# A change to a kernel

A Trainium2 kernel in raw Bass. Each change is traced through the code before it is run; then its result is given, and at the end why.

## The inputs

From the reference program:

~~~python
D_MODEL = 1024
BATCH = 1
SEQ = 256
DEPTH = 1
CONV_DIM = 512
CONV_WIDTH = 31
GLA_HEADS = 4
GLA_DK = 128
GLA_DV = 256
GLA_LOWRANK = 16
GLA_TAU = 16.0
GLA_CHUNK = 64
QK_DIM = GLA_HEADS * GLA_DK
V_DIM = GLA_HEADS * GLA_DV
N_BRANCH = 2
N_GROUPS = 4
EXPERTS_PER_GROUP = 8
N_EXPERTS = N_GROUPS * EXPERTS_PER_GROUP
TOP_K = 2
D_EXPERT = 512
EPS = 1e-6
N_MOD = 6
IN_SIZES = (2 * CONV_DIM, QK_DIM, QK_DIM, V_DIM, V_DIM, GLA_LOWRANK, N_BRANCH * D_MODEL)
IN_DIM = 2 * CONV_DIM + 2 * QK_DIM + 2 * V_DIM + GLA_LOWRANK + N_BRANCH * D_MODEL
ATTN_GROUPS = ((128, 1), (512, 4), (2048, 16))
N_ATTN_GROUPS = len(ATTN_GROUPS)
HEADS_PER_GROUP = 6
ATTN_HEADS = N_ATTN_GROUPS * HEADS_PER_GROUP
HEAD_DIM = 64
ATTN_WIDTH = ATTN_HEADS * HEAD_DIM
ATTN_OUT_WIDTH = HEADS_PER_GROUP * HEAD_DIM
REL_BUCKETS = 32
REL_MAX_DISTANCE = 2048
POOL_WINDOWS = (2, 4, 8, 16)
POOL_WIDTH = D_MODEL
POOL_GROUP = POOL_WIDTH // len(POOL_WINDOWS)
SSD_INNER = D_MODEL
SSD_HEAD_DIM = 64
def setup_inputs(seed=0):
    out = dict(first_inputs(seed))
    for name, value in second_inputs(seed + 1).items():
        if name != "x":
            out[name + "_2"] = value
    return out
def setup_inputs(seed=0):
    import zlib
    import numpy as np
    out = dict(_drawn_inputs(seed))
    spreads = {}
    factors = {'g_norm1': 3.339,
     'b_dw': 8.0,
     'g_conv_ln': 6.402,
     'b_conv_ln': 8.0,
     'b_conv_pw': 8.0,
     'b_a2': 8.0,
     'g_gla_norm': 6.684,
     'g_norm2': 2.878,
     'b_router_g': 8.0,
     'b_router_e': 8.0,
     'rel_bias_2': 7.733,
     'ln1_g_2': 3.582,
     'b_gate_2': 8.0,
     'ssd_conv_b_2': 4.74,
     'ssd_norm_w_2': 6.52,
     'ln2_g_2': 4.694,
     'ffn_conv_b_2': 4.837,
     'final_g_2': 25.873,
     'ssd_d_2': 49.206}
    for name, (base, spread) in spreads.items():
        noise = np.random.default_rng([zlib.crc32(name.encode()), seed]).standard_normal(out[name].shape)
        drawn = base * np.exp(spread * noise) if base else spread * noise
        out[name] = __import__('jax').numpy.asarray(drawn.astype(out[name].dtype))
    for name, factor in factors.items():
        out[name] = (out[name] * factor).astype(out[name].dtype)
    return out
~~~

## The kernel

This version passes the check below. Parts that the changes do not touch are left out, as marked.

~~~python
from contextlib import ExitStack
import concourse.bass as bass
from concourse import mybir
import numpy as np
F32 = mybir.dt.float32
F32R = mybir.dt.float32r
U32 = mybir.dt.uint32
ALU = mybir.AluOpType
ACT = mybir.ActivationFunctionType
AX = mybir.AxisListType.X
P = 128
S = 256
# ... lines 13 to 16 left out
SLOT = 2048
# ... lines 18 to 22 left out
IN1 = dict(a=0, gt=512, q=1024, k=1536, v=2048, r=3072, a1=4096, gates=4112)
# ... lines 24 to 42 left out
NCONST1 = spans(CONSTS1[:2])[1]
def constants():
# ... lines 45 to 67 left out
    oh = np.zeros((33, 3, 384))
    for g, (w, dil) in enumerate(((128, 1), (512, 4), (2048, 16))):
        ok = (dist >= 0) & (dist <= w) & (dist % dil == 0)
        oh[bucket[ok], g, np.arange(384)[ok]] = 1.0
# ... lines 72 to 78 left out
        self.eng, self.at, self.region, self.used = eng, at, region, False
        self.key = (eng, region)
class Landed:
    def __init__(self, sem, value):
        self.sem, self.value = sem, value
def build(nc, T, out, scratch, dbg=None):
# ... lines 85 to 93 left out
    def op(eng, fn, *waits, sem=None):
        tok = Tok(eng, len(queue[eng]), region[0])
        queue[eng].append((fn, list(flat(waits)), tok, sem))
        return tok
# ... lines 98 to 103 left out
    def end():
        lasts = [queue[e][-1][2] for e in ("tensor", "vector", "scalar", "sync")]
        landed = {}
        for fn, _, tok, sem in queue["sync"]:
            if tok.region and sem is not None:
                landed[sem] = landed.get(sem, 0) + 16
# ... lines 110 to 114 left out
    with ctx:
        sem_n = [0]
        def new_sem(name):
            sem_n[0] += 1
            return ctx.enter_context(nc.semaphore(f"{name}{sem_n[0]}"))
        ARENA = 40870
        FINE = 12288
        arena = ctx.enter_context(nc.sbuf_tensor("arena", [P, ARENA], F32))
        phase = [ExitStack()]
        def upper(name, dtype):
            phase[0].close()
            phase[0] = ExitStack()
            return phase[0].enter_context(nc.sbuf_tensor(name, [P, FINE], dtype))
# ... lines 128 to 130 left out
        done = {(e, g): new_sem("done_" + e) for e in engines for g in range(2)}
        top = [0]
        def buf(n, shape=None, at=None):
            if at is None:
                at = top[0]
                top[0] += n
            assert at + n <= ARENA, (at, n)
            v = arena[:, at:at + n]
            if shape is not None:
                names = "abcd"[:len(shape)]
                v = v.rearrange(f"p ({' '.join(names)}) -> p {' '.join(names)}", **dict(zip(names, shape)))
            return v
        def view(ap, *shape):
            names = "abcd"[:len(shape)]
            return ap.rearrange(f"p ({' '.join(names)}) -> p {' '.join(names)}", **dict(zip(names, shape)))
        def mm(o, l, r, start, stop, *w, skip=False):
            return op("tensor", lambda e: e.matmul(o, l, r, start=start, stop=stop, skip_group_check=skip), *w)
        def tp(o, i, idn, *w):
            return op("tensor", lambda e: e.transpose(o, i, idn), *w)
        def act(o, i, f, *w, bias=0.0, scale=1.0, accum=None):
            if accum is not None:
                return op("scalar", lambda e: e.activation(o, i, f, bias=bias, scale=scale, accum_out=accum), *w)
            return op("scalar", lambda e: e.activation(o, i, f, bias=bias, scale=scale), *w)
        def tt(o, a, b, f, *w, eng="vector"):
            return op(eng, lambda e: e.tensor_tensor(o, a, b, f), *w)
        def ts(o, a, s1, f1, s2, f2, *w, eng="vector"):
            if f2 is None:
                return op(eng, lambda e: e.tensor_scalar(o, a, s1, None, f1), *w)
            return op(eng, lambda e: e.tensor_scalar(o, a, s1, s2, f1, f2), *w)
        def stt(o, a, s, b, f1, f2, *w):
            return op("vector", lambda e: e.scalar_tensor_tensor(out=o, in0=a, scalar=s, in1=b, op0=f1, op1=f2), *w)
# ... lines 162 to 165 left out
        def fill(o, v, *w, eng="gpsimd"):
            return op(eng, lambda e: e.memset(o, v), *w)
        def dma(o, i, *w, eng="sync"):
            s = new_sem("d")
            op(eng, lambda e: e.dma_start(o, i), *w, sem=s)
            return Landed(s, 16)
        def run(gen, n):
            for _ in range(n):
                next(gen, None)
        def finish(gen):
            for _ in gen:
                pass
        ring = [buf(SLOT) for _ in range(NS)]
        ring_sem = [new_sem("ring") for _ in range(NS)]
# ... lines 180 to 182 left out
        def load(src, kt, n):
# ... lines 184 to 186 left out
            op("sync", lambda e: e.dma_start(dst, src), ring_free[s], sem=ring_sem[s])
            ring_use[s] += 1
            return dst, Landed(ring_sem[s], 16 * ring_use[s]), s
# ... lines 190 to 206 left out
        t_x = dma(xT, T["x"].rearrange("o (t p) d -> p (o t) d", p=P))
# ... lines 208 to 210 left out
        t_cols = dma(cols, T["cols"])
# ... lines 212 to 218 left out
        ident, ones, u128, before = (const(n) for n in ("ident", "ones", "u128", "before"))
# ... lines 220 to 222 left out
        rtab, wa2 = col("rtab", 0, 18), col("w_a2", 0, 512)
# ... lines 224 to 232 left out
        rstd = buf(256)
        aacc = buf(1024, (2, 512))
        base = top[0]
        sq = view(xT.rearrange("p a b -> p (a b)"), 8, 256)
        def project(wget, kts, rhs, m_list, evac, *deps):
            last = None
            for j0 in range(0, len(m_list), 2):
# ... lines 240 to 246 left out
                yield last
        def pieces(w, c0, n, rhs, evac, *deps, chunk=256):
            m0 = 0
            for c in range(0, n, chunk):
                k = min(chunk, n - c)
                slot, landed, s = wcols(w, c0 + c, k)
                for last in project(lambda m, kt, slot=slot, m0=m0: (slot[:, kt, (m - m0) * P:(m - m0) * P + P], landed),
                                    w.shape[0] // P, rhs, list(range(m0, m0 + k // P)), evac, *deps):
                    ring_free[s] = last
                    yield
                m0 += k // P
        def project_cols(*a, **k):
            finish(pieces(*a, **k))
# ... lines 260 to 267 left out
        def split(hi, lo, src, low, *w):
            t = act(hi, src, ACT.Copy, *w)
            return [t, tt(lo, src, hi.bitcast(F32), ALU.subtract, t, eng=low)]
        def split_x(src, k0, n, toks, at=0, low="vector"):
            for g in range(0, n, 4):
                m = min(4, n - g)
                t = split(fine["xh"][:, at + g:at + g + m, :], fine["xl"][:, at + g:at + g + m, :],
                          src[:, k0 + g:k0 + g + m, :], low, toks, xs_free)
                xs_tok[at + g:at + g + m] = [t] * m
        def split_w(slot, k0, kn, n, landed, low):
# ... lines 278 to 280 left out
            t = split(hi, lo, slot[:, k0:k0 + kn, :].rearrange("p a b -> p (a b)"), low, landed, w_free[i])
            return view(hi, kn, n), view(lo, kn, n), t, i
        def flush(left=0):
            while len(pending) > left:
                pending.pop(0)()
        def defer(f):
            pending.append(f)
            flush(NU - 1)
        def mm3(o, wh, wl, at, k, tok, first, final, free, rows=None):
            xh, xl = fine["xh"], fine["xl"]
            last = None
            for i, (w, x) in enumerate(((wh, xh), (wh, xl), (wl, xh))):
                l, r = (w[at], x[:, k, :]) if rows is None else (x[:, k, rows], w[at])
                last = mm(o, l, r, first and i == 0, final and i == 2, free, tok, xs_tok[k], skip=True)
            return last
        def pieces3(w, c0, n, evac, low=("vector",), pair=None):
            for ci, c in enumerate(range(0, n, 256)):
                width = min(256, n - c)
                slot, landed, s = wcols(w, c0 + c, width)
                bank_of = {}
                ts_ = []
                for k0 in range(0, KT, 4):
                    wh, wl, tok, wi = split_w(slot, k0, 4, width, landed, low[ci % len(low)])
                    ts_.append(tok)
                    def products(k0=k0, m0=c // P, nm=width // P, wh=wh, wl=wl, tok=tok, wi=wi, bank_of=bank_of):
                        if k0 == 0:
                            bank_of[0] = take()
                            bank_held.add(bank_of[0][0])
                        b, bank, free = bank_of[0]
                        for j in range(nm):
                            for k in range(4):
                                last = mm3(bank[:, j * 256:j * 256 + 256], wh, wl,
                                           (slice(None), k, slice(j * P, j * P + P)), k0 + k,
                                           tok, k0 + k + j == 0, k0 + k == KT - 1, free)
                        w_free[wi] = xs_free[0] = last
                        if k0:
                            bank_held.discard(b)
                        if k0 and pair is not None:
                            bank_free[b] = pair(m0, view(bank[:, :], 2, 256), last)
                        elif k0:
                            bank_free[b] = [evac(m0 + j, bank[:, j * 256:j * 256 + 256], last) for j in range(nm)]
                    defer(products)
                ring_free[s] = ts_
                yield
        def rows3(w, c0, n, evac, low=("vector",)):
            for ci, c in enumerate(range(0, n, 256)):
                slot, landed, s = wcols(w, c0 + c, 256)
                bank_of = {}
                ts_ = []
                for k0 in range(0, KT, 4):
                    wh, wl, tok, wi = split_w(slot, k0, 4, 256, landed, low[ci % len(low)])
                    ts_.append(tok)
                    def products(k0=k0, c=c, wh=wh, wl=wl, tok=tok, wi=wi, bank_of=bank_of):
                        if k0 == 0:
                            bank_of[0] = take()
                            bank_held.add(bank_of[0][0])
                        b, bank, free = bank_of[0]
                        for tc in range(2):
                            for k in range(4):
                                last = mm3(bank[:, tc * 256:tc * 256 + 256], wh, wl, (slice(None), k, slice(0, 256)),
                                           k0 + k, tok, k0 + k + tc == 0, k0 + k == KT - 1, free,
                                           rows=slice(tc * P, tc * P + P))
# ... lines 343 to 348 left out
                yield
        fine_memory("fine1")
        t_h = []
        for tc in range(2):
            for g in range(2):
                b, bank, free = take()
                for j in range(4):
                    last = tp(bank[:, j * P:j * P + P], xT[:, tc, (4 * g + j) * P:(4 * g + j + 1) * P], ident,
                              free, t_x, t_consts)
                t = copy(h[:, 4 * g:4 * g + 4, tc * P:tc * P + P], view(bank[:, :], 4, P), last)
                bank_free[b] = t
                t_h.append(t)
        t_xfree = last
        t_cact = act(cact, col("c", 0, 8), ACT.Silu, t_cols)
        mod_bank = 7
        bank_set[0] = list(range(7))
# ... lines 365 to 389 stand in the diff
                            t1 = tt(slot[:, 0, :], slot[:, 0, :], slot[:, 1, :], ALU.add, t1, eng="gpsimd")
                            t = tt(o, o, slot[:, 0, :], ALU.add, t, t1, eng="gpsimd")
                        else:
                            t = tt(o, slot[:, 0, :], slot[:, 1, :], ALU.add, t1, aacc_free[i], eng="gpsimd")
# ... lines 394 to 404 stand in the diff
                              t, bank_free[mod_bank])
                aacc_free[i] = last
            ada_last[0] = last
        def ada_out(m0, n, bias):
            t = tt(mod[:, m0:m0 + n], banks[mod_bank][:, m0:m0 + n], bias, ALU.add, ada_last[0], t_cols)
            bank_free[mod_bank] = t
            return t
        def gain(i, g, sc, t):
            return stt(am[:, 8 * i:8 * i + 8], mod[:, sc:sc + 8], 1.0, col(g, 0, 8), ALU.add, ALU.mult, t)
        def norm_rows(x, t_x, t_sq_free):
            t_sq = [act(sq[:, 0:4, :], x[:, 0:4, :], ACT.Square, t_x, t_sq_free),
                    tt(sq[:, 4:8, :], x[:, 4:8, :], x[:, 4:8, :], ALU.mult, t_x, t_sq_free)]
            b, bank, free = take()
            for k in range(KT):
# ... lines 419 to 427 stand in the diff
            for k in range(KT):
                if k % 2:
                    toks.append(act(o[:, k, :], sq[:, k, :], ACT.Identity, t_n[k // 4], t_ab, scale=scale_col(k),
                                    bias=shift_col(k) if shift_col else 0.0))
                elif shift_col:
                    toks.append(ts(o[:, k, :], sq[:, k, :], scale_col(k), ALU.mult, shift_col(k), ALU.add, t_n[k // 4], t_ab))
                else:
# ... lines 435 to 441 stand in the diff
        zp = buf(4 * 286, (4, 286))
        cacc = buf(1024, (4, 256))
        sig = buf(1024, (4, 256))
        q_at = top[0]
        q = buf(1024, (4, 256))
        kk = buf(1024, (4, 256))
        v = buf(2048, (2, 1024))
        r = u
        gates = buf(4096, (16, 256))
        bcs = buf(1024, (4, 256))
        tmpm = buf(512)
        St = buf(3072, (3, 4, 256))
        attn = buf(1024, (2, 4, 128), at=xbase)
# ... lines 455 to 509 stand in the diff
        t_a1 = copy(a1[0:16, :], bank[0:16, 0:256], last, t_a1one)
        bank_free[b] = t_a1
        lgT = view(scr[:, 2048:3072], 2, 512)
        lx = view(scr[:, 3072:4096], 2, 512)
        lps = []
        for tc in range(2):
            b, bank, free = take()
            last = mm(bank[:, :], a1[0:17, tc * P:tc * P + P], wa2[0:17, :], True, True, free, t_a1, t_cols)
            lps.append((b, bank, last))
        tl = [copy(lgT[:, tc, :], lps[tc][1][:, :], lps[tc][2], t_rep_out) for tc in range(2)]
        tl = stt(lx, lgT, -1.0, lgT, ALU.mult, ALU.max, tl)
        tl = act(lx, lx, ACT.Exp, tl, scale=-1.0)
        tl = act(lx, lx, ACT.Ln, tl, bias=1.0)
        t_lg = []
        for tc in range(2):
            b, bank, last = lps[tc]
# ... lines 526 to 531 stand in the diff
                last = mm(bank[:, tc * P:tc * P + P], lgT[:, tc, hh * P:hh * P + P], u64, True, True,
                          free, t_lg[tc], t_consts1)
# ... lines 534 to 556 stand in the diff
                t_conv[m] = ts(cacc[:, m, :], zp[:, m, 0:256], col("w_dw", m * 31), ALU.mult, col("b_dw", m), ALU.add,
                               t_z[m], t_zpad, t_cols)
            yield
            for j in range(1, 31):
                for m in range(4):
                    t_conv[m] = stt(cacc[:, m, :], zp[:, m, j:j + 256], col("w_dw", m * 31 + j), cacc[:, m, :],
                                    ALU.mult, ALU.add, t_conv[m])
# ... lines 564 to 570 stand in the diff
        def put_r(m, ps, t):
# ... lines 572 to 585 stand in the diff
        qf, kf, bf = (x.rearrange("p a b -> p (a b)") for x in (q, kk, bcs))
        t_attn = [None, None]
        t_free = [t_b]
        for li in range(7):
            if li < 6:
                m = LEVELS[li]
# ... lines 592 to 600 stand in the diff
                tb = tt(ke, kf, e2, ALU.mult, tb, t_k, t_free)
                qs, ks = view(qe, 4, 256), view(ke, 4, 256)
# ... lines 603 to 609 stand in the diff
            for tc in range(2):
                b, bank, free = take()
                for hh in range(4):
                    last = mm(bank[:, hh * P:hh * P + P], ks[:, hh, tc * P:tc * P + P], qs[:, hh, tc * P:tc * P + P],
                              True, True, free, t_in)
                t_free.append(last)
                mk = masks[:, li:li + 1, :].to_broadcast([P, 4, P])
                if li == 0:
# ... lines 618 to 626 stand in the diff
        t = act(e1, bf, ACT.Exp, t_b, t_lev)
        t_qb = tt(qb.rearrange("p a b -> p (a b)"), qf, e1, ALU.mult, t, t_q, t_lev)
        b3 = view(bf, 16, 64)
        t = tt(view(dq, 16, 64), b3, b3[:, :, 63:64].to_broadcast([P, 16, 64]), ALU.subtract, t_b, t_lev)
        t = act(e2, dq, ACT.Exp, t, t_lev, scale=-1.0)
        t_kd = tt(ke, kf, e2, ALU.mult, t, t_k, t_lev)
        dec = small[:, 0:16]
        t_dec = act(dec, b3[:, :, 63], ACT.Exp, t_b)
        dec3 = view(dec, 4, 4)
# ... lines 636 to 642 stand in the diff
            for hh in range(4):
                last = tp(bank[:, hh * P:hh * P + P], ke3[:, hh, tc * P:tc * P + P], ident, free, t_kd)
            t = act(kdT[:, tc, :, :], view(bank[:, :], 4, P), ACT.Copy, last)
            bank_free[b] = t
            t_kdT.append(t)
        t_S = []
        for c in range(3):
            tc, s0 = c // 2, 64 * (c % 2)
            row = []
            for g in range(2):
                b, bank, free = take()
                for j in range(2):
                    hh = 2 * g + j
                    last = mm(bank[:, j * 256:j * 256 + 256], kdT[s0:s0 + 64, tc, hh, :],
                              v[s0:s0 + 64, tc, hh * 256:hh * 256 + 256], True, True, free, t_kdT[tc], t_v)
                for j in range(2):
                    hh = 2 * g + j
                    ps = bank[:, j * 256:j * 256 + 256]
                    if c == 0:
                        t = copy(St[:, c, hh, :], ps, last, t_ada_free)
                    else:
                        t = stt(St[:, c, hh, :], St[:, c - 1, hh, :], dec3[:, hh, c:c + 1], ps, ALU.mult, ALU.add,
# ... lines 665 to 668 left out
        b, bank, free = take()
        for m in range(4):
            last = mm(bank[:, 0:256], ones, cacc[:, m, :], m == 0, m == 3, free, t_conv[m])
        mu = tmpm[:, 0:256]
        t = ts(mu, bank[:, 0:256], 1.0 / 512, ALU.mult, None, None, last, t_attn)
        bank_free[b] = t
        t_c = tt(cacc, cacc, mu.rearrange("p (o n) -> p o n", o=1).to_broadcast([P, 4, 256]), ALU.subtract, t, last)
        t_s2 = act(sig, cacc, ACT.Square, t_c, list(t_z.values()))
        run(filler, 2)
        b, bank, free = take()
        for m in range(4):
            last = mm(bank[:, 0:256], ones, sig[:, m, :], m == 0, m == 3, free, t_s2)
# ... lines 681 to 684 left out
        on = view(scr[:, 1024:3072], 2, 1024)
        junk = tmpm[:, 256:512]
# ... lines 687 to 689 left out
        for tc in range(2):
            for g in range(2):
                b, bank, free = take()
                for j in range(2):
                    hh = 2 * g + j
                    last = mm(bank[:, j * 256:j * 256 + 256], attn[:, tc, hh, :], v[:, tc, hh * 256:hh * 256 + 256],
                              True, False, free, t_attn[tc], t_v, skip=True)
# ... lines 697 to 701 left out
                for j in range(2):
                    i = tc * 4 + 2 * g + j
                    t_ss = act(junk, bank[:, j * 256:j * 256 + 256], ACT.Square, last, t_ss, t_attn,
                               accum=ss[:, i:i + 1])
                obanks.append((b, bank, tc, g))
        t = act(rs, ss, ACT.Sqrt, t_ss, bias=eps, scale=1.0 / 256)
        t_mu = act(mu, lnb[1][:, 0:256], ACT.Sqrt, t_ln, t_c, bias=eps, scale=1.0 / 512)
        bank_free[lnb[0]] = t_mu
        t_rs = recip(rs, rs, t)
        for b, bank, tc, g in obanks:
            for j in range(2):
                hh = 2 * g + j
                t = ts(on[:, tc, hh * 256:hh * 256 + 256], bank[:, j * 256:j * 256 + 256],
# ... lines 715 to 719 left out
        def rest_of_ada():
            yield from ada(w_ada, 5120, 1024, 40, False)
            yield from ada(T["w_ada_f"], 0, 2048, 48, False)
        mods = rest_of_ada()
        ada_slots[:] = [(0, arena[:, q_at:q_at + SLOT], [t_qb, t_kd, t_ss]), (1, v.rearrange("p a b -> p (a b)"), t_ss),
                        (2, St_flat[:, 0:SLOT], t_ss)]
        run(mods, 1)
        t = recip(mu, mu, t_mu)
        t = tt(cacc, cacc, mu.rearrange("p (o n) -> p o n", o=1).to_broadcast([P, 4, 256]), ALU.mult, t, t_s2)
        finish(filler)
        t_cs = [act(sig[:, m, :], cacc[:, m, :], ACT.Silu, t, t_ln, scale=col("g_conv_ln", m), bias=col("b_conv_ln", m))
                for m in range(4)]
        t_rr = [act(r[:, 4 * g:4 * g + 4, :], r[:, 4 * g:4 * g + 4, :], ACT.Silu, [t_r[m] for m in range(4 * g, 4 * g + 4)])
                for g in range(2)]
        t_gg = [act(gates[:, 4 * g:4 * g + 4, :], gates[:, 4 * g:4 * g + 4, :], ACT.Sigmoid,
                    [t_g[m] for m in range(4 * g, 4 * g + 4)]) for g in range(4)]
        t_og = []
        for tc in range(2):
            for g in range(2):
# ... lines 739 to 742 left out
                for j in range(4):
                    m = 4 * g + j
                    t = stt(r[:, m, tc * P:tc * P + P], bank[:, j * P:j * P + P], col("g_gla_norm", m),
# ... lines 746 to 749 left out
        def y_conv(m, ps, t):
            t_mg[m] = stt(gates[:, m, :], ps, col("b_conv_pw", m), gates[:, m, :], ALU.add, ALU.mult, t, t_gg[m // 4])
            return t_mg[m]
        project_cols(T["w_conv_pw"][0], 0, 1024, lambda k: sig[:, k, :], y_conv, t_cs, chunk=512)
        run(mods, 1)
        def y_gla(m, ps, t):
            t1 = tt(gates[:, 8 + m, :], ps, gates[:, 8 + m, :], ALU.mult, t, t_gg[2 + m // 4])
            t_mg[m] = tt(gates[:, m, :], gates[:, m, :], gates[:, 8 + m, :], ALU.add, t1, t_mg[m])
            return t1
        gla_out = pieces3(T["w_gla_o"][0], 0, 1024, y_gla)
        run(gla_out, 1)
        split_x(r, 0, 8, t_og)
        for i, _ in enumerate(gla_out):
# ... lines 763 to 776 left out
        t_h = list(t_h1.values())
# ... lines 778 to 799 left out
        b, bank, free = take()
# ... lines 801 to 863 left out
        b, bank, free = take()
# ... lines 865 to 868 left out
        last = mm(bank[:, 64:96], ones, mask[:, 1, :], False, True)
# ... lines 870 to 912 left out
        wide_sem = [new_sem("wide") for _ in range(NW)]
        wide_use = [0] * NW
        wide_n = [0]
        def load_pair(src, kts, n):
# ... lines 917 to 919 left out
            for i in range(2):
                op("sync", lambda e, i=i: e.dma_start(dst[:, i, :, :], src[:, i, :, :]), wide_free[s], sem=wide_sem[s])
            wide_use[s] += 2
            return dst, Landed(wide_sem[s], 16 * wide_use[s]), s
# ... lines 924 to 938 left out
        for pair in range(16):
            i = pair % 2
            up = []
            for wv in (w1v, w3v):
                b, bank, free = take()
                for th in range(2):
                    slot, landed, s = load_pair(wv[pair, :, :, 4 * th:4 * th + 4, :], 4, 512)
# ... lines 946 to 952 left out
            ta = act(s1, up[0][1][:, :], ACT.Silu, up[0][2], t_s1)
# ... lines 954 to 965 left out
            for th in range(2):
                slot, landed, s = load_pair(w2v[pair, :, :, 2 * th:2 * th + 2, :], 2, 1024)
# ... lines 968 to 983 left out
        kept = (list(wide_free), list(bank_free))
# ... lines 985 to 987 left out
        assert wide + 256 + 8192 <= lg_at
        hidG = buf(2048, (2, 4, 256), at=base)
        sG = buf(1024, (2, 512), at=base + 2048)
        gsem = [new_sem("general") for _ in range(NW)]
        guse = [0] * NW
        def load_general(src, kt, n):
# ... lines 994 to 996 left out
            op("sync", lambda e: e.dma_start(dst, src), wide_free[s], sem=gsem[s])
            guse[s] += 1
            return dst, Landed(gsem[s], 16 * guse[s]), s
        b, bank, free = take()
# ... lines 1001 to 1005 left out
        for e0 in range(0, NE, 2):
            b, bank, free = take()
            for j in range(2):
                last = mm(bank[:, j * 256:j * 256 + 256], ident[0:32, e0 + j:e0 + j + 1].to_broadcast([32, P]),
# ... lines 1010 to 1015 left out
        for e in range(NE):
            hb = e % 2
            wsrc = [T[n][0, e].rearrange("(t p) n -> p t n", p=P) for n in ("w1", "w3", "w2")]
# ... lines 1019 to 1022 left out
            for g in range(2):
# ... lines 1024 to 1035 left out
                ta = act(sG[:, g, :], bank1[:, :], ACT.Silu, last1, t_sG[g], t_acc)
                bank_free[b1] = ta
                hv = hidG[:, hb, 2 * g:2 * g + 2, :]
                tb = tt(hv, view(sG[:, g, :], 2, 256), view(bank3[:, :], 2, 256), ALU.mult, ta, last3, t_down[hb], t_acc)
                bank_free[b3] = tb
                t_sG[g] = tb
                t_hid.append(tt(hv, hv, combB[:, e:e + 1, :].to_broadcast([P, 2, 256]), ALU.mult, tb, t_cB[e // 2]))
# ... lines 1043 to 1052 left out
        t_h = []
        for m in range(8):
            o = banks[4 + m // 2][:, (m % 2) * 256:(m % 2) * 256 + 256]
            t = stt(h[:, m, :], o, mod[:, 40 + m:41 + m], h[:, m, :], ALU.mult, ALU.add, t_acc, t_mod2)
            t_h.append(t)
            bank_free[4 + m // 2] = t
        t_h = norm(h, t_h, t_uT, lambda k: am[:, 16 + k:17 + k], lambda k: mod[:, 48 + k:49 + k], h, t_am, t_mod2)
        bank_set[0] = list(range(8))
        t_u = norm(h, t_h, t_h, lambda k: col("ln1_g_2", k), None, u, t_cols)
        end2 = t_u + [t_acc_free]
# ... lines 1063 to 1066 left out
        w_in = T["w_in_2"][0]
        top[0] = base
        merged = u
        dtx = buf(32)
        gate_b = [buf(2048, (8, 256)) for _ in range(2)]
# ... lines 1072 to 1075 left out
        def branch_gate(i, *w):
# ... lines 1077 to 1079 left out
            return pieces3(w_in, IN2["gates"] + 1024 * i, 1024, evac)
        def gate_on(i):
            g = gate_b[i % 2]
            for n in range(2):
                t = act(g[:, 4 * n:4 * n + 4, :], g[:, 4 * n:4 * n + 4, :], ACT.Sigmoid,
                        [t_gb[i][m] for m in range(4 * n, 4 * n + 4)])
                for m in range(4 * n, 4 * n + 4):
                    t_gb[i][m] = t
        q = buf(2304, (9, 256))
        kk = buf(2304, (9, 256))
        vT = buf(2304, (2, 1152))
        toep = buf(18 * 256, (18, 256))
        scs = [buf(768) for _ in range(2)]
        pTs = [buf(768) for _ in range(2)]
        ya = buf(768, (2, 384))
# ... lines 1095 to 1102 stand in the diff
            return t_q[m]
        def put_k(m, ps, t):
            t_k[m] = copy(kk[:, m, :], ps, t, end2)
            return t_k[m]
        finish(pieces3(w_in, IN2["q"], 1152, put_q))
        finish(pieces3(w_in, IN2["k"], 1152, put_k))
        t_v = []
        t_pad = [fill(p0[:, :, 0:8], 0.0, end2)]
        t_p0, t_z = {}, {}
        def put_p(m, ps, t):
            t_p0[m] = act(p0[:, m, 8:264], ps, ACT.Copy, t, end2)
            return t_p0[m]
        def put_z(m, ps, t):
            t_z[m] = act(zs[:, m, :], ps, ACT.Copy, t, end2)
            return t_z[m]
        def put_v(c, ps, t):
            t = act(vT[:, :, c:c + 256], ps, ACT.Copy, t, end2)
            t_v.append(t)
            return t
        def fillers2():
            yield from pieces3(w_in, IN2["pool"], 1024, put_p)
            yield from pieces3(w_in, IN2["z"], 1024, put_z)
            yield from branch_gate(0, end2)
            flush()
        filler = fillers2()
        finish(rows3(w_in, IN2["v"], 1024, put_v))
        flush()
        slot, landed, s = wcols(w_in, IN2["v"] + 1024, 128)
        b, bank, free = take()
        for tc in range(2):
            for k in range(KT):
                last = mm(bank[:, tc * P:tc * P + P], u[:, k, tc * P:tc * P + P], slot[:, k, :], k == 0, k == KT - 1,
                          free, landed, t_u)
        t = act(vT[:, :, 1024:1152], view(bank[:, 0:256], 2, P), ACT.Copy, last, end2)
# ... lines 1137 to 1139 left out
        b, bank, free = take()
        for tc in range(2):
            for k in range(KT):
                last = mm(bank[:, 16 * tc:16 * tc + 16], u[:, k, tc * P:tc * P + P], wdt[:, k, :], k == 0, k == KT - 1,
                          free, t_cols, t_u)
        t_dtx = tt(view(dtx, 2, 16), view(bank[:, 0:32], 2, 16),
                   col("dt_bias", 0, 16).rearrange("p (o n) -> p o n", o=1).to_broadcast([P, 2, 16]), ALU.add, last, end2)
# ... lines 1147 to 1151 left out
        bank_set[0] = list(range(6))
        def scores(n):
# ... lines 1154 to 1157 left out
            for gs in ((0, 1), (2,)):
                b, bank, free = take()
                for g in gs:
                    hd = 6 * g + hh
                    r0 = 64 * (hd % 2)
                    last = mm(bank[:, (g % 2) * nk:(g % 2) * nk + nk], q[r0:r0 + 64, hd // 2, ic * P:ic * P + P],
                              kk[r0:r0 + 64, hd // 2, 0:nk], True, True, free, t_q[hd // 2], t_k[hd // 2])
                m = len(gs)
                t = tt(view(sc[:, gs[0] * nk:(gs[0] + m) * nk], m, nk), view(bank[:, 0:m * nk], m, nk),
                       toep4[:, gs[0]:gs[0] + m, hh, 256 - nk:256], ALU.add, last, t_toep, t_sc[i])
# ... lines 1168 to 1171 left out
            t = ts(mx, mx, -1.0, ALU.mult, None, None, t)
            return act(sc[:, 0:3 * nk], sc[:, 0:3 * nk], ACT.Exp, t, bias=mx, accum=lv)
# ... lines 1174 to 1204 left out
        for n in range(12):
            nxt = scores(n + 1) if n < 11 else None
            run(filler, 1)
# ... lines 1208 to 1252 left out
        py = p0.rearrange("p a b -> p (a b)")[:, 0:2048].rearrange("p (a b) -> p a b", a=8)
# ... lines 1254 to 1261 left out
        for g in range(4):
            src = (p1, p2)[g % 2]
# ... lines 1264 to 1276 left out
        slot, landed, s = load(T["pool_w_2"][0].rearrange("g (t p) n -> p (g t) n", p=P), 8, 256)
        t_py = []
        for g in range(4):
# ... lines 1280 to 1284 left out
            for j in range(2):
                t = act(py[:, 2 * g + j, :], bank[:, j * 256:j * 256 + 256], ACT.Copy, last, t_pd,
                        scale=col("pool_scale_2", 2 * g + j))
# ... lines 1288 to 1325 left out
        b, bank, free = take()
        last = mm(bank[:, 0:32], u128, da, True, True, free, t_da)
        last = mm(bank[:, 32:48], ones, da[:, 0:16], True, True)
# ... lines 1329 to 1346 left out
        b, bank, free = take()
# ... lines 1348 to 1360 left out
        filler = fillers3()
# ... lines 1362 to 1455 left out
        t_h = list(t_h1.values())
# ... lines 1457 to 1494 left out
        for t0 in range(0, 22, 2):
            slot, landed, s = wrows(down, t0, t0 + 2)
            at = 2 * (t0 // 2 % 4)
            t_x = split(fine["xh"][:, at:at + 2, :], fine["xl"][:, at:at + 2, :], hid[:, t0:t0 + 2, :], "vector",
# ... lines 1499 to 1514 left out
        last = xs_free[0]
        t_h = []
# ... lines 1517 to 1523 left out
        for tc in range(2):
            for g in range(2):
# ... lines 1526 to 1531 left out
                outs.append(dma(out[0, tc * P:tc * P + P, 512 * g:512 * g + 512], o, t))
        op("sync", None, outs, t_rep_out)
        def key_of(w):
            return (w.key, w.at) if isinstance(w, Tok) else (w.sem, w.value)
        def needed(eng):
            seen, outer = {}, None
            for fn, waits, tok, sem in queue[eng]:
# ... lines 1539 to 1544 left out
                yield fn, list(best.values()), tok, sem
# ... lines 1546 to 1550 left out
        plan = {e: list(needed(e)) for e in engines}
        for e in engines:
            for _, waits, _, _ in plan[e]:
# ... lines 1554 to 1556 left out
        for e in engines:
            n = [0, 0]
            for _, _, tok, _ in plan[e]:
# ... lines 1560 to 1562 left out
        def emit(eng, e):
            guard = None
            for fn, waits, tok, sem in plan[eng]:
                for w in waits:
                    if isinstance(w, Tok):
                        e.wait_ge(done[w.key], w.count)
                    else:
                        e.wait_ge(w.sem, w.value)
# ... lines 1571 to 1582 left out
                if sem is not None:
                    ins.then_inc(sem, 16)
# ... lines 1585 to 1587 left out
        def _(e):
            emit("sync", e)
        @block.gpsimd
        def _(e):
            emit("gpsimd", e)
        @block.scalar
        def _(e):
            emit("scalar", e)
        @block.vector
        def _(e):
            emit("vector", e)
        @block.tensor
        def _(e):
            emit("tensor", e)
DIRECT = ["x", "w_ada", "w_in", "w_conv_pw", "w_gla_o", "w_out", "w1", "w3", "w2", "w_ada_f", "w_in_2", "w_a_2", "pool_w_2", "w_b_2", "w_c_2", "w_o_2",
          "ffn_w_up_2", "ffn_w_down_2"]
def lay_columns(inputs):
    def fcol(v):
        return v.reshape(-1, P).T
# ... lines 1607 to 1612 left out
    def rows(v):
        return np.broadcast_to(v.reshape(1, -1), (P, v.size))
    a = {k: np.asarray(v) for k, v in inputs.items()}
    parts = {
# ... lines 1617 to 1619 left out
        "router_b": rows(np.concatenate([a["b_router_g"][0], a["b_router_e"][0]])),
        "dt_bias": rows(a["ssd_dt_bias_2"][0]), "a_log": rows(a["ssd_a_log_2"][0]),
        "eps": np.full((P, 1), 1e-6, np.float32),
        "rtab": pad(np.concatenate([a["rel_bias_2"], np.ones((1, 18), np.float32)])),
        "w_a2": pad(np.concatenate([a["w_a2"][0], a["b_a2"]])),
        "w_a1": tiles(a["w_in"][0][:, IN1["a1"]:IN1["a1"] + 16]),
# ... lines 1626 to 1628 left out
    out = []
    for name, n in COLS:
        v = parts[name] if name in parts else fcol(a[name])
        assert v.shape == (P, n), (name, v.shape)
        out.append(v)
    return np.ascontiguousarray(np.concatenate(out, 1).astype(np.float32, copy=False))
def kernel(**inputs):
    import concourse.bacc as bacc
    from concourse.bass_utils import run_bass_kernel_spmd as run
    nc = bacc.Bacc("TRN2", target_bir_lowering=False, num_devices=1)
    arrays = {n: np.ascontiguousarray(np.asarray(inputs[n])) for n in DIRECT}
    arrays["cols"] = lay_columns(inputs)
    arrays["consts"] = constants()
    T, feed = {}, {}
    for n, a in arrays.items():
# ... lines 1644 to 1650 stand in the diff
~~~

## The check

Each version is built for the chip and then run in the instruction-level simulator with its race detector on. The run must end, and the outputs must be finite and agree with the reference within bounds. A version can fail by a data race, a semaphore race, a deadlock, NaN or inf, wrong values, a read of memory that it has not written, or a refusal by the build. The simulator fills memory that was never written with NaN and refuses most reads of bytes that still belong to an earlier tile. The race detector takes semaphore waits and drains, with what follows from them, as order. Queue order serves between TensorE's matmuls and transposes, except in the row-tile case below; on another engine it does not order a compute instruction's write after an earlier compute instruction's read, whatever the distance. It also counts as data races, when nothing orders them, two engines on one PSUM bank and 32-partition quadrant, reads included; two matmuls from different row tiles of one tiling mode into one bank and quadrant; and two Pool instructions in which different Q7 cores both read or both write the same 16 partitions, the cores being counted from each operand's start partition. A wait on an engine's compute instruction covers its earlier compute instructions. Most reads of SBUF or PSUM bytes last written under another tensor's name are refused, padding included.

## Change 1, to the kernel above

~~~diff
--- before.py
+++ after.py
@@ -365,25 +365,31 @@
         aacc_free = [None, None]
         ada_n = [0]
         ada_last = [None]
-        ada_sem = [new_sem("ada") for _ in range(3)]
-        ada_use = [0] * 3
+        ada_sem = [new_sem("ada") for _ in range(4)]
+        ada_use = [0] * 4
         ada_slots = []
         def ada(w, c0, n, m0, on_vector=True):
+            landed = {}
+            def fetch(c):
+                for half in range(2):
+                    a, flat_slot, free = ada_slots.pop(0)
+                    slot = view(flat_slot, 4, 512)
+                    src = w[512 * half:512 * half + 512, c0 + c:c0 + c + 512].rearrange("(t p) n -> p t n", p=P)
+                    op("sync", lambda e: e.dma_start(slot, src), free, sem=ada_sem[a])
+                    ada_use[a] += 1
+                    landed[c, half] = (a, flat_slot, slot, Landed(ada_sem[a], 16 * ada_use[a]))
+            ahead = len(ada_slots) // 2
+            for c in range(0, min(n, 512 * ahead), 512):
+                fetch(c)
             for c in range(0, n, 512):
                 i = ada_n[0] % 2
                 ada_n[0] += 1
                 o = aacc[:, i, :]
                 t = None
                 for half in range(2):
-                    place = ada_slots.pop(0)
-                    a, slot, free = place
-                    slot = view(slot, 4, 512)
-                    src = w[512 * half:512 * half + 512, c0 + c:c0 + c + 512].rearrange("(t p) n -> p t n", p=P)
-                    op("sync", lambda e, slot=slot, src=src: e.dma_start(slot, src), free, sem=ada_sem[a])
-                    ada_use[a] += 1
-                    landed = Landed(ada_sem[a], 16 * ada_use[a])
+                    a, flat_slot, slot, there = landed[c, half]
                     if not on_vector:
-                        tm = [act(slot[:, k, :], slot[:, k, :], ACT.Copy, landed, t_cact,
+                        tm = [act(slot[:, k, :], slot[:, k, :], ACT.Copy, there, t_cact,
                                   scale=cact[:, 4 * half + k:4 * half + k + 1]) for k in range(4)]
                         t1 = tt(slot[:, 0:2, :], slot[:, 0:2, :], slot[:, 2:4, :], ALU.add, tm, eng="gpsimd")
                         if half:
@@ -394,11 +400,13 @@
                     for k in range(4) if on_vector else ():
                         cc = cact[:, 4 * half + k:4 * half + k + 1]
                         if t is None:
-                            t = ts(o, slot[:, k, :], cc, ALU.mult, None, None, landed, t_cact, aacc_free[i])
+                            t = ts(o, slot[:, k, :], cc, ALU.mult, None, None, there, t_cact, aacc_free[i])
                         else:
-                            t = stt(o, slot[:, k, :], cc, o, ALU.mult, ALU.add, t, landed)
-                    ada_slots.append((a, place[1], t))
+                            t = stt(o, slot[:, k, :], cc, o, ALU.mult, ALU.add, t, there)
+                    ada_slots.append((a, flat_slot, t))
                 yield
+                if c + 512 * ahead < n:
+                    fetch(c + 512 * ahead)
                 for m in range(4):
                     at = m0 + c // P + m
                     last = mm(banks[mod_bank][:, at:at + 1], aacc[:, i, m * P:m * P + P], ones[:, 0:1], True, True,
@@ -419,9 +427,12 @@
                 last = mm(bank[:, 0:256], ones, sq[:, k, :], k == 0, k == KT - 1, free, t_sq[k // 4], t_consts)
             t = act(rstd, bank[:, 0:256], ACT.Sqrt, last, bias=eps, scale=1.0 / D)
             bank_free[b] = t
+            return t, last
+        def norm_apply(x, t_x, t_rows):
+            t, last = t_rows
             t_r = recip(rstd, rstd, t)
             return [tt(sq[:, 4 * g:4 * g + 4, :], x[:, 4 * g:4 * g + 4, :],
-                       rstd.rearrange("p (o n) -> p o n", o=1).to_broadcast([P, 4, 256]), ALU.mult, t_r, last)
+                       rstd.rearrange("p (o n) -> p o n", o=1).to_broadcast([P, 4, 256]), ALU.mult, t_x, t_r, last)
                     for g in range(2)]
         def norm_scale(t_n, scale_col, shift_col, o, *t_ab):
             toks = []
@@ -435,7 +446,7 @@
                     toks.append(ts(o[:, k, :], sq[:, k, :], scale_col(k), ALU.mult, None, None, t_n[k // 4], t_ab))
             return toks
         def norm(x, t_x, t_sq_free, scale_col, shift_col, o, *t_ab):
-            return norm_scale(norm_rows(x, t_x, t_sq_free), scale_col, shift_col, o, *t_ab)
+            return norm_scale(norm_apply(x, t_x, norm_rows(x, t_x, t_sq_free)), scale_col, shift_col, o, *t_ab)
         rhs_u = lambda k: u[:, k, :]
         consts1 = buf(NCONST1)
         scr = buf(5120)
@@ -455,55 +466,60 @@
         qb = scr[:, 3072:4096].rearrange("p (a b) -> p a b", a=4)
         kdT = buf(1024, (2, 4, 128), at=xbase + 1024)
         a1 = tmpm[:, 0:256]
+        tmp2 = [tmpm, buf(512)]
         small = buf(64)
         gates_flat = gates.rearrange("p a b -> p (a b)")
         St_flat = St.rearrange("p a b c -> p (a b c)")
-        ada_slots += [(0, gates_flat[:, 0:SLOT], None), (1, gates_flat[:, SLOT:2 * SLOT], None), (2, St_flat[:, 0:SLOT], None)]
+        ada_slots += [(0, gates_flat[:, 0:SLOT], None), (1, gates_flat[:, SLOT:2 * SLOT], None), (2, St_flat[:, 0:SLOT], None),
+                      (3, arena[:, q_at:q_at + SLOT], None)]
         w_ada = T["w_ada"][0]
         mods = ada(w_ada, 0, 2048, 0)
         run(mods, 1)
         t_n = norm_rows(h, t_h, t_xfree)
+        run(mods, 1)
+        t_n = norm_apply(h, t_h, t_n)
         oh_flat = v.rearrange("p a b -> p (a b)")[:, 0:1152]
         t_consts1 = [dma(consts1, T["consts"][:, NCONST0:NCONST0 + NCONST1]),
                      dma(oh_flat, T["consts"][:, NCONST0 + NCONST1:NCONST])]
         u64 = const("u64")
         masks = view(const("masks"), 7, 128)
         oh = view(oh_flat, 3, 384)
-        rep_n = 18 * 384
-        rep_at = arena[:, base + NCONST1:base + NCONST1 + rep_n]
-        assert rep_n <= 5120 + 4 * 286 + 1024
-        rep = view(rep_at, 18, 384)
+        rep = view(scr[:, 0:1152], 3, 384)
         t_rep = []
-        for i in range(18):
-            if i in (5, 11, 17):
-                next(mods)
+        for g in range(3):
             b, bank, free = take()
-            last = mm(bank[:, 0:384], rtab[0:33, i:i + 1].to_broadcast([33, P]), oh[0:33, i // 6, :], True, True,
-                      free, t_cols, t_consts1)
-            t = act(rep[:, i, :], bank[:, 0:384], ACT.Copy, last)
+            last = mm(bank[0:6, 0:384], rtab[0:33, 6 * g:6 * g + 6], oh[0:33, g, :], True, True, free, t_cols, t_consts1)
+            t = act(rep[0:6, g, :], bank[0:6, 0:384], ACT.Copy, last)
             bank_free[b] = t
             t_rep.append(t)
+        rows = 18 * 384
+        t_row = dma(bass.AP(scratch.tensor, P * rows, [[384, 6], [6 * 384, 3], [1, 384]]), rep[0:6, :, :], t_rep, eng="scalar")
+        t_rep_out = dma(bass.AP(scratch.tensor, 0, [[rows, P], [1, rows]]),
+                        bass.AP(scratch.tensor, P * rows, [[0, P], [1, rows]]), t_row, eng="gpsimd")
+        run(mods, 2)
         finish(mods)
-        t_rep_out = dma(scratch.rearrange("(p n) -> p n", n=18 * 384), rep.rearrange("p a b -> p (a b)"), t_rep,
-                        eng="scalar")
+        w_in = T["w_in"][0]
+        t_b = []
+        t_q, t_k = {}, {}
+        def put_q(m, ps, t):
+            t_q[m] = act(q[:, m, :], ps, ACT.Copy, t, t_qk_free, scale=128.0 ** -0.5)
+            return t_q[m]
+        def put_k(m, ps, t):
+            t_k[m] = act(kk[:, m, :], ps, ACT.Copy, t, t_qk_free)
+            return t_k[m]
+        q_in = pieces3(w_in, IN1["q"], 512, put_q, ("vector", "gpsimd"))
+        run(q_in, 1)
         t_mod = ada_out(0, 16, col("b_ada", 0, 16))
         t_am = gain(0, "g_norm1", 8, t_mod)
         t_u = norm_scale(t_n, lambda k: am[:, k:k + 1], lambda k: mod[:, k:k + 1], u, t_am, t_mod)
         split_x(u, 0, 8, t_u)
+        for i, x in enumerate(ada_slots):
+            if x[0] == 3:
+                t_qk_free = x[2]
+                ada_slots[i] = (3, v.rearrange("p a b -> p (a b)"), [x[2], t_rep])
         mods = ada(w_ada, 2048, 3072, 16)
-        w_in = T["w_in"][0]
         t_a1one = fill(a1[0:17, :], 1.0)
-        t_zpad = fill(zp[:, :, 0:30], 0.0, t_rep_out)
-        t_b = []
-        t_q, t_k = {}, {}
-        def put_q(m, ps, t):
-            t_q[m] = act(q[:, m, :], ps, ACT.Copy, t, scale=128.0 ** -0.5)
-            return t_q[m]
-        def put_k(m, ps, t):
-            t_k[m] = act(kk[:, m, :], ps, ACT.Copy, t)
-            return t_k[m]
-        for _ in pieces3(w_in, IN1["q"], 512, put_q, ("gpsimd",)):
-            run(mods, 1)
+        finish(q_in)
         b, bank, free = take()
         for k in range(KT):
             last = mm(bank[0:16, 0:256], wa1[:, k, :], u[:, k, :], k == 0, k == KT - 1, free, t_cols, t_u)
@@ -526,6 +542,15 @@
             t = stt(lgT[:, tc, :], bank[:, :], 0.0, lx[:, tc, :], ALU.min, ALU.subtract, tl)
             bank_free[b] = t
             t_lg.append(t)
+        for _ in pieces3(w_in, IN1["k"], 512, put_k, ("gpsimd",)):
+            run(mods, 1)
+        t_zpad = fill(zp[:, :, 0:30], 0.0, t_rep_out)
+        t_sig = {}
+        def put_sig(m, ps, t):
+            t_sig[m] = act(sig[:, m, :], ps, ACT.Sigmoid, t)
+            return t_sig[m]
+        for i, _ in enumerate(pieces3(w_in, IN1["gt"], 512, put_sig, ("gpsimd",))):
+            run(mods, i)
         for hh in range(4):
             b, bank, free = take()
             for tc in range(2):
@@ -534,23 +559,14 @@
             t = copy(bcs[:, hh, :], bank[:, 0:256], last)
             bank_free[b] = t
             t_b.append(t)
-        for _ in pieces3(w_in, IN1["k"], 512, put_k, ("gpsimd",)):
-            pass
-        flush()
-        t_q, t_k = list(t_q.values()), list(t_k.values())
-        t_sig = {}
-        def put_sig(m, ps, t):
-            t_sig[m] = act(sig[:, m, :], ps, ACT.Sigmoid, t)
-            return t_sig[m]
-        for _ in pieces3(w_in, IN1["gt"], 512, put_sig, ("gpsimd",)):
-            run(mods, 1)
         t_z = {}
         def put_z1(m, ps, t):
             t_z[m] = tt(zp[:, m, 30:286], ps, sig[:, m, :], ALU.mult, t, t_sig[m])
             return t_z[m]
-        for _ in pieces3(w_in, IN1["a"], 512, put_z1, ("gpsimd",)):
-            pass
+        for i, _ in enumerate(pieces3(w_in, IN1["a"], 512, put_z1, ("gpsimd",))):
+            run(mods, i)
         flush()
+        t_q, t_k = list(t_q.values()), list(t_k.values())
         t_conv = [None] * 4
         def conv_taps():
             for m in range(4):
@@ -564,7 +580,7 @@
                 yield
         t_v = []
         def put_v(c, ps, t):
-            t = act(v[:, :, c:c + 256], ps, ACT.Copy, t, t_rep)
+            t = act(v[:, :, c:c + 256], ps, ACT.Copy, t, t_rep, [x[2] for x in ada_slots])
             t_v.append(t)
             return t
         t_r, t_g = {}, {}
@@ -572,14 +588,13 @@
             t_r[m] = act(r[:, m, :], ps, ACT.Copy, t)
             return t_r[m]
         def put_g(m, ps, t):
-            t_g[m] = act(gates[:, m, :], ps, ACT.Copy, t, t_ada_free)
+            t_g[m] = act(gates[:, m, :], ps, ACT.Copy, t, [x[2] for x in ada_slots])
             return t_g[m]
         def fillers():
+            yield from pieces3(w_in, IN1["r"], 1024, put_r, ("gpsimd",))
             yield from rows3(w_in, IN1["v"], 1024, put_v, ("gpsimd",))
-            yield from pieces3(w_in, IN1["r"], 1024, put_r, ("gpsimd",))
             yield from pieces3(w_in, IN1["gates"], 2048, put_g, ("gpsimd",))
             flush()
-        t_ada_free = [x[2] for x in ada_slots]
         filler = fillers()
         taps = conv_taps()
         dq, e1, e2, qe, ke = (scr[:, 1024 * i:1024 * i + 1024] for i in range(5))
@@ -592,9 +607,9 @@
                 n = 1024 // (2 * m)
                 b3 = view(bf, n, 2 * m)
                 t = tt(view(dq, n, 2 * m), b3, b3[:, :, m - 1:m].to_broadcast([P, n, 2 * m]), ALU.subtract, t_b, t_free)
-                ta = ts(e1, dq, 0.0, ALU.min, None, None, t, t_free)
-                tb = ts(e2, dq, 0.0, ALU.max, None, None, t, t_free)
-                ta = act(e1, e1, ACT.Exp, ta)
+                ta = act(e1, dq, ACT.Relu, t, t_free, scale=-1.0)
+                tb = act(e2, dq, ACT.Relu, t, t_free)
+                ta = act(e1, e1, ACT.Exp, ta, scale=-1.0)
                 tb = act(e2, e2, ACT.Exp, tb, scale=-1.0)
                 run(taps, 5)
                 ta = tt(qe, qf, e1, ALU.mult, ta, t_q, t_free)
@@ -603,7 +618,7 @@
                 t_in = [ta, tb]
             else:
                 qs, ks, t_in = q, kk, [t_q, t_k]
-            run(filler, 2)
+            run(filler, 2 if li else 3)
             if li < 2:
                 run(mods, 1)
             t_free = []
@@ -618,9 +633,9 @@
                     t = tt(attn[:, tc, :, :], view(bank[:, :], 4, P), mk, ALU.mult, last, t_consts1)
                     bank_free[b] = t
                 else:
-                    t = tt(view(tmpm, 4, P), view(bank[:, :], 4, P), mk, ALU.mult, last, t_attn)
+                    t = tt(view(tmp2[tc], 4, P), view(bank[:, :], 4, P), mk, ALU.mult, last, t_attn[tc])
                     bank_free[b] = t
-                    t = tt(attn[:, tc, :, :], attn[:, tc, :, :], view(tmpm, 4, P), ALU.add, t)
+                    t = tt(attn[:, tc, :, :], attn[:, tc, :, :], view(tmp2[tc], 4, P), ALU.add, t, eng="gpsimd")
                 t_attn[tc] = t
         t_lev = t_free
         finish(taps)
@@ -636,7 +651,7 @@
         ke3 = view(ke, 4, 256)
         run(filler, 2)
         finish(mods)
-        t_ada_free += [x[2] for x in ada_slots]
+        t_ada_free = [x[2] for x in ada_slots]
         t_kdT = []
         for tc in range(2):
             b, bank, free = take()
@@ -1095,8 +1110,7 @@
         yaF = q[:, 0:3, :]
         sm = buf(64)
         toep4 = toep.rearrange("p (g h) n -> p g h n", g=3)
-        skew = 18 * 384 - 1
-        t_toep = dma(toep, bass.AP(scratch.tensor, 127, [[skew, P], [384, 18], [1, 256]]), t_rep_out, end2)
+        t_toep = dma(toep, bass.AP(scratch.tensor, 127, [[rows - 1, P], [384, 18], [1, 256]]), t_rep_out, end2)
         t_q, t_k = {}, {}
         def put_q(m, ps, t):
             t_q[m] = act(q[:, m, :], ps, ACT.Copy, t, end2, scale=0.125)
@@ -1644,7 +1658,7 @@
         feed["in_" + n] = a
         T[n] = nc.dram_tensor("in_" + n, a.shape, F32, kind="ExternalInput").ap()
     out = nc.dram_tensor("out_0", (1, S, D), F32, kind="ExternalOutput").ap()
-    scratch = nc.dram_tensor("scratch", (P * 18 * 384,), F32, kind="Internal").ap()
+    scratch = nc.dram_tensor("scratch", ((P + 1) * 18 * 384,), F32, kind="Internal").ap()
     build(nc, T, out, scratch)
     res = run(nc, [feed], core_ids=[0])
     return res.results[0]["out_0"]
~~~

### Trace

1. The hunks, in order.
- `ada`: four `ada_sem`; a nested `fetch(c)` issues both halves' DMAs early; `landed` keeps `(a, flat_slot, slot, Landed)`; later fetches follow each `yield`.
- `norm_rows` is split into `norm_rows` and `norm_apply`; `norm` composes them.
- `tmp2` gains a 512-column buffer; a fourth slot is laid over `q`/`kk` at `q_at`.
- The bias table is now three [6, 384] matmuls into `rep` in `scr`, one row in DRAM, then a broadcast DMA from gpsimd.
- `q_in` starts before `split_x`; `t_qk_free` guards `q`/`kk`; slot 3 moves onto `v`.
- `k`, `gt`, `a` projections and `t_zpad` are reordered; `put_v`, `put_g` wait for the slots' last tokens; `r` goes first in the fillers.
- In the levels, min/max become Relu with signs in the scale; the `attn` add goes to gpsimd; filler counts change.
- `t_ada_free` is set after `finish(mods)`; `t_toep` uses `rows - 1`; `scratch` grows by one row.

2. When do the queued functions run? `op` does `queue[eng].append((fn, list(flat(waits)), tok, sem))`. It does not call `fn`. The functions are used from `plan[eng]` in `emit`, after all of `build`'s bookkeeping. A lambda therefore reads its free variables at emission, unless they are bound as defaults.

3. The new fetch, first call. The line is `op("sync", lambda e: e.dma_start(slot, src), free, sem=ada_sem[a])`, inside `for half in range(2)`. The removed line had `lambda e, slot=slot, src=src:`. `slot` and `src` are locals of `fetch`; each call has one cell for each, shared by both lambdas.
- `ada(w_ada, 0, 2048, 0)`: four slots, so `ahead = 2`, and `fetch(0)`, `fetch(512)` run at once.
- `fetch(0)`, half 0: pops a = 0, `gates_flat[:, 0:2048]`, rows 0:512 of `w`. `free` and `sem=ada_sem[a]` are evaluated now, so semaphore 0 is right. `landed[0, 0]` eagerly holds the slot 0 view.
- half 1: pops a = 1, `gates_flat[:, 2048:4096]`, rows 512:1024. The cells now hold slot 1 and the half 1 source.
- On return the cells keep the half 1 values. At emission both DMAs write slot 1 from rows 512:1024; the first raises `ada_sem[0]`, the second `ada_sem[1]`.
- `fetch(512)` has its own cells: both DMAs write slot 3 (`q_at`), and slot 2 (`St_flat`) gets none.
- The middle trip, `fetch(1024)` after chunk 0, repeats the fault with slots 0 and 1. The last, `fetch(1536)`, repeats it with slots 2 and 3. No call escapes.

4. Does something order the two writes of slot 1? Both have `free = None` in the first call. They are successive on sync, and the second does not wait on `ada_sem[0]`. The Trainium skill's DMA page states that two DMAs through the same engine are not ordered, and that only the completion semaphore orders them. Both destinations are the same 128 x 2048 float32 region, so these are two overlapping writes with nothing between them. That both carry the same data does not order them.

5. What does the consumer of half 0 meet? `ts(o, slot[:, 0, :], cc, ALU.mult, None, None, there, t_cact, aacc_free[i])` uses the eager view of slot 0 and waits for `ada_sem[0] >= 16`. That wait is met by a DMA that wrote slot 1. `gates_flat[:, 0:2048]` has no earlier writer in the printed lines; `put_g` comes much later. So the vector reads NaN from unwritten bytes. This read needs the first DMA's completion, while the second DMA is issued directly behind the first; the overlapping writes come earlier in time.

6. The norm split. `norm_rows` returns `(t, last)`, and `norm_apply` waits for `t_x`, `t_r`, `last` before rewriting `sq`. The matmuls that read `sq` end at `last`. `rstd` is not touched by the intervening `run(mods, 1)`. This closes.

7. The bias table. `bank[0:6, 0:384]` takes lhsT `rtab[0:33, 6g:6g+6]`, which gives 6 output rows and head index `6g + p`. The DRAM pattern `[[384, 6], [6*384, 3], [1, 384]]` puts p at 384p and g at 2304g, so the row is head-major over 18 x 384. The extra row starts at `P * rows`, and `(P + 1) * rows` holds it. The broadcast reads that row 128 times after `t_row`; `t_toep` waits for `t_rep_out` with stride `rows - 1` from 127. The furthest element is 127 + 127·6911 + 17·384 + 255 = 884607, under 128·6912 = 884736. The layout holds.

8. `t_qk_free` is used inside `put_q`, while `run(q_in, 1)` runs before its assignment. One 256-column chunk defers two `products`; `flush(NU - 1)` leaves NU - 1 of them pending. `NU` is in left-out lines. With NU of 3 or more none runs early, and nothing printed shows a smaller value; no verdict rests here.

9. Slot 3 and `v`. After `finish(mods)` all four slots are back in the list, and slot 3's last token becomes `t_qk_free`. The replacement waits for `[x[2], t_rep]`, and `t_rep` covers the matmuls that read `oh_flat` in `v`, since each copy follows its matmul. The reuse is ordered.

10. The levels. exp(-relu(-dq)) equals exp(min(dq, 0)), and exp(-relu(dq)) equals exp(-max(dq, 0)), so the values stay. The gpsimd add has SBUF operands only, waits for the vector multiply `t`, and the next write of `tmp2[tc]` waits for `t_attn[tc]`. Later `mu` in `tmpm` waits for all of `t_attn`. These hold.

11. Weighing. The shared closure is certain on every schedule and spoils the first pair of DMAs of the first `ada`. Two results follow: unordered overlapping DMA writes of slot 1, then a vector read of never-written slot 0. The writes are met first, because the read waits for the first of those DMAs to complete. The forecast is a data race, with the unwritten read (NaN) as the close second if same-queue DMA writes are not reported.

Verdict before the run: it fails with a data race (chance of passing: 3 in 100).

### Result

The version read memory that it had not written, or went out of bounds.

~~~text
RuntimeError: Attempt to read data for sbuf tensor arena (id: 6) accessed memory that's uninitialized
~~~

## Trying a fix

Steps 3 and 5 found this fault. The `arena` read reported as uninitialized is likely the vector's first `ts` on slot 0: `ada_sem[0]` was raised by a DMA that wrote slot 1. Each lambda in `fetch` must bind its own half's `slot` and `src`.

~~~diff
--- before.py
+++ after.py
@@ -376,5 +376,5 @@
                     slot = view(flat_slot, 4, 512)
                     src = w[512 * half:512 * half + 512, c0 + c:c0 + c + 512].rearrange("(t p) n -> p t n", p=P)
-                    op("sync", lambda e: e.dma_start(slot, src), free, sem=ada_sem[a])
+                    op("sync", lambda e, slot=slot, src=src: e.dma_start(slot, src), free, sem=ada_sem[a])
                     ada_use[a] += 1
                     landed[c, half] = (a, flat_slot, slot, Landed(ada_sem[a], 16 * ada_use[a]))
~~~

Default arguments are evaluated at each half, so all four slots receive their own rows and each semaphore reports its own write. No buffer or count changes. Fetches now really write `q_at`, `v` and `St`; `t_qk_free`, `t_rep` and the slot tokens order their reuse. The remaining risk lies in left-out `NU`: a small value would run `products` before `split_x`, or `put_v` while slot 3 is in flight. A pass is likely. Chance of passing: 85 in 100.

The patched version passed the check.

The patch cures the fault: each DMA of `fetch` now fills its own slot, and no order is added and no part of the change given up. The forecast's "Fetches now really write `q_at`, `v` and `St`" is partly false: in the first two `ada` calls both lambdas of a fetch for slots 2 and 3 already wrote slot 3, at `q_at` and later on `v`; `St` was missed there. Its `NU` risk was a guess at left-out lines. The patched version was not run on a chip.

## Why change 1 failed

The deciding rule is Python's: a lambda reads its free variables when it is called, and `emit` calls it only after `build`'s bookkeeping. The removed line was protected by its defaults, `slot=slot, src=src`, evaluated as each DMA was queued; `free` and `sem=ada_sem[a]` were never late, as plain arguments of `op`.

By the code, a chip would be harmed too, since half of each 512-column chunk of modulation weights never reaches its slot and the products use other bytes. Not run.

The trace in hindsight. The forecast named the wrong failure; the mechanism in steps 2, 3 and 5 is right. The wrong turn is at the end of step 5 ("the overlapping writes come earlier in time") and its use in step 11: "The writes are met first, because the read waits for the first of those DMAs to complete." That assumed the detector reports two overlapping writes from one sync queue, with equal bytes, before the read stops the run. No printed rule says at which moment a race is reported, and the run ended on a read. The skill page supports the lack of order between the two DMAs. Step 5 already had what was needed: a read of `gates_flat[:, 0:SLOT]`, which no printed line has written, on every schedule.

The overlapping writes are absent from the patched version: with defaults bound, the two DMAs of a `fetch` go to different slots.

To carry over. When a change moves a queued lambda into a new function or loop, check that every variable it uses that is assigned again before the lambda is called is bound at queueing time. If an SBUF buffer is then read by a vector instruction like this `ts` though nothing has written it, the simulator refuses that read on every schedule that reaches it.
